# A change to a kernel

A Trainium2 kernel in raw Bass. Each change is traced through the code before it is run; then its result is given, and at the end why.

## The inputs

From the reference program:

~~~python
D_MODEL = 1024
BATCH = 1
SEQ = 512
DEPTH = 2
CONV_GROUPS = 8
CONV_GROUP_DIM = 64
CONV_DIM = CONV_GROUPS * CONV_GROUP_DIM
CONV_WIDTH = 3
GLA_HEADS = 4
GLA_DK = 64
GLA_DV = 128
GLA_RANK = 16
GLA_TAU = 16.0
GLA_CHUNK = 64
SWA_HEADS = 8
SWA_KV_HEADS = 2
SWA_HEAD_DIM = 64
SWA_WINDOW = 128
SWA_BLOCK = 128
ROPE_THETA = 500000.0
ROPE_DIM = SWA_HEAD_DIM // 4
N_BRANCHES = 3
BRANCH_WIDTH = 512
D_FF = 4 * D_MODEL
NORM_EPS = 1e-6
SPLITS = (CONV_DIM, CONV_DIM, CONV_DIM,
          GLA_HEADS * GLA_DK, GLA_HEADS * GLA_DK, GLA_HEADS * GLA_DV, GLA_HEADS * GLA_DV, GLA_RANK,
          SWA_HEADS * SWA_HEAD_DIM, SWA_KV_HEADS * SWA_HEAD_DIM, SWA_KV_HEADS * SWA_HEAD_DIM,
          N_BRANCHES * D_MODEL)
N_IN = sum(SPLITS)
kernel_name = "hybrid_conv_gla_swa_parallel_gated"
_drawn_inputs = setup_inputs
def setup_inputs(seed: int = 0) -> dict:
    key = jax.random.key(seed)
    ks = jax.random.split(key, 20)
    f32 = jnp.float32
    nrm = lambda k, shape, scale: jax.random.normal(k, shape, f32) * scale
    x = jax.random.normal(ks[0], (BATCH, SEQ, D_MODEL), f32)
    positions = jnp.broadcast_to(jnp.arange(SEQ, dtype=jnp.int32)[None, :], (BATCH, SEQ))
    return {
        "x": x,
        "positions": positions,
        "norm1_w": 1.0 + nrm(ks[1], (DEPTH, D_MODEL), 0.02),
        "w_in": nrm(ks[2], (DEPTH, D_MODEL, N_IN), D_MODEL ** -0.5),
        "conv_w": nrm(ks[3], (DEPTH, CONV_WIDTH, CONV_DIM), CONV_WIDTH ** -0.5),
        "conv_b": nrm(ks[4], (DEPTH, CONV_DIM), 0.02),
        "gla_wa2": nrm(ks[5], (DEPTH, GLA_RANK, GLA_HEADS * GLA_DK), GLA_RANK ** -0.5),
        "gla_ba": nrm(ks[6], (DEPTH, GLA_HEADS * GLA_DK), 0.1),
        "gla_onorm_w": 1.0 + nrm(ks[7], (DEPTH, GLA_DV), 0.02),
        "q_norm_w": 1.0 + nrm(ks[8], (DEPTH, SWA_HEAD_DIM), 0.02),
        "k_norm_w": 1.0 + nrm(ks[9], (DEPTH, SWA_HEAD_DIM), 0.02),
        "sinks": nrm(ks[10], (DEPTH, SWA_HEADS), 0.5),
        "w_branch": nrm(ks[11], (DEPTH, N_BRANCHES, BRANCH_WIDTH, D_MODEL), BRANCH_WIDTH ** -0.5),
        "w_o": nrm(ks[12], (DEPTH, D_MODEL, D_MODEL), D_MODEL ** -0.5),
        "norm2_w": 1.0 + nrm(ks[13], (DEPTH, D_MODEL), 0.02),
        "w_up": nrm(ks[14], (DEPTH, D_MODEL, D_FF), D_MODEL ** -0.5),
        "w_down": nrm(ks[15], (DEPTH, D_FF, D_MODEL), D_FF ** -0.5),
    }
def setup_inputs(seed=0):
    import zlib
    import numpy as np
    out = dict(_drawn_inputs(seed))
    spreads = {}
    factors = {'conv_b': 4.375,
     'gla_ba': 2.973,
     'gla_onorm_w': 6.801,
     'q_norm_w': 8.0,
     'k_norm_w': 8.0,
     'sinks': 56.848}
    for name, (base, spread) in spreads.items():
        noise = np.random.default_rng([zlib.crc32(name.encode()), seed]).standard_normal(out[name].shape)
        drawn = base * np.exp(spread * noise) if base else spread * noise
        out[name] = __import__('jax').numpy.asarray(drawn.astype(out[name].dtype))
    for name, factor in factors.items():
        out[name] = (out[name] * factor).astype(out[name].dtype)
    return out
~~~

## The kernel

This version passes the check below. Parts that the changes do not touch are left out, as marked.

~~~python
import concourse.bass as bass
from concourse import mybir
from contextlib import ExitStack
import numpy as np
D_MODEL, SEQ, DEPTH = 1024, 512, 2
P = 128
KT = D_MODEL // P
TT = SEQ // P
CONV_DIM, GLA_HEADS, GLA_DK, GLA_DV, GLA_RANK, GLA_CHUNK = 512, 4, 64, 128, 16, 64
SWA_HEADS, SWA_KV, SWA_DIM = 8, 2, 64
N_BRANCH, BRANCH_W, D_FF = 3, 512, 4096
BK = BRANCH_W // P
# ... lines 13 to 19 left out
SLAB_COLS = 256
KVA_COLS = 256
QUARTERS = 4
SPLIT = 4
# ... lines 24 to 39 stand in the diff
UNIT = {u: i for i, u in enumerate(LAYER)}
UNITS = len(LAYER)
def step_of(word):
    return word.rstrip("0123456789"), int("0" + word[len(word.rstrip("0123456789")):])
def pieces_of(word):
    unit, _, some = word.partition(".")
    whole = range(TT) if step_of(unit)[0] in TOKEN_KINDS else range(2)
    return unit, [int(c) for c in some] if some else list(whole)
# ... lines 48 to 56 left out
cb2 +gate3 PV6 PT7 +br0 cb3 gate0 PV7 +br1 gate1 +br2 gate2 gate3""".split()
DVE_ORDER = """+gk1 UT0 UT1 UT2 UT3 RN +kva0 NROW gk0 +kva1 +kva2 gk1 +kva3 +sq0 +sq1 +sq2 kva0 kva1 kva2 kva3 +sq3 AT +gv0 ZA ZB
+gv1 sq0 sq1 sq2 sq3 +gv2 X0 +gv3 QS +gr0 QM +gr1 X1 QR +gr2 ATT0 +gr3 ATT1 SC0 +cx0 SM0 SC1 KV0 SM1 +cx1 KV1 PV0 +cx2
# ... lines 60 to 92 stand in the diff
    elif UNIT[_u] % 2:
        SLAB[_u] = SLAB[LAYER[UNIT[_u] - 1]]
    else:
        SLAB[_u] = len(set(SLAB.values()))
SLABS = len(set(SLAB.values()))
ACC_BANKS = {}
for _u in LAYER:
    _kind, _i = step_of(_u)
# ... lines 101 to 106 stand in the diff
            ACC_BANKS[f"p{_i // 2}"] = [0, 1] if _even else [2, 3]
    elif _kind == "up":
        ACC_BANKS[_u] = [(_i % 8 + 2 * (_i // 8 % 2)) % 4]
    elif _kind in ("gq", "gk"):
        ACC_BANKS[_u] = [_i + 2 * (_kind == "gk")]
    else:
        ACC_BANKS[_u] = [_i % 4]
# ... lines 114 to 124 left out
def add_fills(layer, words):
    for word in words:
        FILL[layer, word] = len(FILL)
for _l in range(DEPTH):
    for _word in PE_ORDER:
        _name = pieces_of(_word)[0]
        _kind, _i = step_of(_name)
        if _name in UNIT or (_kind == "UT" and _l == 0):
            continue
        if _kind in ("KV", "SC", "ZA", "ATT", "GO"):
            add_fills(_l, [f"{_word}a", f"{_word}b"])
        elif _kind == "PT":
# ... lines 137 to 143 stand in the diff
X_RIGHT = TT
PC = dict(cw=0, cb=12, ba=16, on=18, qn=19, kn=19 + SWA_DIM, sink=19 + 2 * SWA_DIM)
# ... lines 146 to 155 left out
def hybrid_trunk(nc, x, x_cols, positions, params, w_in, gla_wa2, w_branch, w_o, w_up, w_down, norms, consts, gmask, out):
# ... lines 157 to 159 left out
    with ctx:
        TILE = 2048
        BASE = -(-nc.sbuf_base // 64) * 64
        def at(name, tile, shape, dt=f32, extra=0):
            return nc.alloc_sbuf_tensor_at(name, [P] + shape, dt, offset=BASE + tile * TILE + extra)
        x_tok = at("x_tokens", 0, [TT, D_MODEL])
# ... lines 166 to 168 left out
        raw4 = [at(f"raw_branch{i}", 24 + 4 * i, [BK, 2 * SLAB_COLS]) for i in range(2)]
        raw_kv = [at(f"raw_kv{i}", 24 + 4 * i, [BK, KVA_COLS]) for i in range(2)]
        wh = [at(f"wh{i}", 32 + 2 * i, [KT, P], f32r) for i in range(SPLIT)]
        wl = [at(f"wl{i}", 40 + 2 * i, [KT, P], f32r) for i in range(SPLIT)]
        wh_rows = [at(f"wh_rows{i}", 32 + 2 * i, [2, SEQ], f32r) for i in range(SPLIT)]
        wl_rows = [at(f"wl_rows{i}", 40 + 2 * i, [2, SEQ], f32r) for i in range(SPLIT)]
        yh = at("yh", 48, [12, SEQ], f32r)
        yl = at("yl", 60, [12, SEQ], f32r)
# ... lines 177 to 184 left out
        kin = at("gla_k_in", 64, [2, SEQ])
        gaT = at("gla_a", 66, [SEQ])
# ... lines 187 to 196 stand in the diff
        pT = at("probs_keys", 91, [2, 4, P])
        th = [at(f"gla_gate_tanh{i}", 93 + i, [SEQ]) for i in range(2)]
        yo = [at(f"gla_o{i}", (104, 93)[i], [2, GLA_HEADS, P]) for i in range(2)]
        T3 = at("temps", 95, [3, SEQ])
        T = [T3[:, i, :] for i in range(3)]
# ... lines 202 to 208 stand in the diff
        h11 = [at("hidden_11_hi", 56, [BK, 2 * P], f32r), at("hidden_11_lo", 58, [BK, 2 * P], f32r)]
        h2 = [at("hidden_12_22_hi", 60, [BK, SEQ], f32r), at("hidden_12_22_lo", 52, [BK, SEQ], f32r)]
        hs = [at("hidden_sums_hi", 70, [BK, 3, 2 * P], f32r), at("hidden_sums_lo", 64, [BK, 3, 2 * P], f32r)]
        hd = [at("hidden_diff_hi", 78, [BK, 2 * P], f32r), at("hidden_diff_lo", 76, [BK, 2 * P], f32r)]
        hs_sum = at("hidden_sums", 64, [BK, 3, 2 * P])
        hd_sum = at("hidden_diff", 76, [BK, 2 * P])
# ... lines 215 to 221 stand in the diff
            t = nc.alloc_sbuf_tensor_at(name, [P] + shape, dt, offset=BASE + o)
            o += -(-4 * int(np.prod(shape)) // 64) * 64
# ... lines 224 to 227 left out
        wa2 = nc.alloc_sbuf_tensor_at("wa2", [GLA_RANK, 256], f32, offset=BASE + o)
# ... lines 229 to 267 left out
        down_full = [sem(f"down_full{i}") for i in range(PAIRS)]
        down_free = [sem(f"down_free{i}") for i in range(PAIRS)]
        sum_3_full = [sem(f"sum_3_full{i}") for i in range(PAIRS)]
        sum_1_full = [sem(f"sum_1_full{i}") for i in range(PAIRS)]
        sum_2_full = [sem(f"sum_2_full{i}") for i in range(PAIRS)]
        sum_4_full = [sem(f"sum_4_full{i}") for i in range(PAIRS)]
        acc_free = [sem(f"acc_free{i}") for i in range(4)]
        bank_free = [sem(f"bank_free{i}") for i in range(4)]
        (par_free, hi_done, lo_done, unit_done, tile_done, bank_full, ready0, rs_ready, a_ready, ga_ready,
         z_biased, softplus_ready, b_ready, gla_exps, gla_qk, kva_read, sq_sq, sq_summed, v_ready, gr_tanh, rg_ready,
         kendT_ready, att_ready, states_ready, yo_sq, yo_summed, ytok_ready, gla_hi, ygla_ready, q_roped, qT_ready,
# ... lines 279 to 292 stand in the diff
        def ahead(l, u):
            n = unit_at(l, u) + AHEAD
# ... lines 295 to 301 stand in the diff
            return (l * SLABS + SLAB[u]) // 2 + 1
# ... lines 303 to 316 stand in the diff
            if kind == "br":
                return raw4[slot][:, :, i % 4 * P:i % 4 * P + P]
# ... lines 319 to 328 left out
        def done(engine, l, u):
            engine.wait_ge(unit_done, unit_at(l, u) + 1 + UNIT_CREDIT)
            b = ACC_BANKS[u][0]
            return acc[b], acc_free[b]
        def tile_ready(engine, l, key, t):
            banks = ACC_BANKS[key]
            if t < len(banks) - 1:
                engine.wait_ge(tile_done, l * TILES + TILE_OF[key] + t + 1)
# ... lines 337 to 346 stand in the diff
            sp.dma_start(cst[:, 0:CC["scan"]], consts[:, 0:CC["scan"]]).then_inc(in_full, 16)
            def load(l, u, source, into=None):
                slot = SLAB[u] % 2
                sp.wait_ge(raw_free[slot], slab_count(l, u))
                sp.dma_start(raw[slot][:] if into is None else into, source).then_inc(raw_full[slot], 16)
            def rows(w, l, first, k, col, n):
                return w[l, first:first + k * P, col:col + n].rearrange("(k p) n -> p k n", p=P)
# ... lines 354 to 372 left out
            for l in range(DEPTH):
# ... lines 374 to 379 left out
                sp.wait_ge(par_free, l + 1)
                sp.dma_start(raw_ga[:], rows(w_in, l, 0, KT, COL["ga"], GLA_RANK)).then_inc(par_full, 16)
                sp.dma_start(par[:], params[l]).then_inc(par_full, 16)
                sp.dma_start(wa2[:], gla_wa2[l]).then_inc(par_full, 16)
                if l == 0:
# ... lines 385 to 409 stand in the diff
                cols = slice(half * SEQ, (half + 1) * SEQ)
                sp.dma_start(out[0, t * P:(t + 1) * P, cols], x_tok[:, t, cols]).then_inc(out_full, 16)
            sp.wait_ge(out_full, 16 * 2 * TT)
        @block.tensor
        def _(pe):
            pe.sem_inc(unit_done, UNIT_CREDIT)
# ... lines 416 to 424 left out
            def unit(l, u, right, pieces=(0, 1), ready=None, ready_at=None, gate=None, back=False):
                n, slot, a = k_tiles(u), unit_at(l, u) % SPLIT, acc[ACC_BANKS[u][0]]
                order = [(k + n // 2) % n if back else k for k in range(n)]
                if 0 in pieces:
                    if l == 0 and u in FIRST:
                        pe.wait_ge(first_lo, FIRST.index(u) + 1)
                    else:
                        pe.wait_ge(lo_done, unit_at(l, u) + 1)
                    open_acc(l, u)
                elif l == 0 and u in FIRST:
                    pe.wait_ge(lo_done, unit_at(l, u) + 1)
                if gate is not None:
                    gate()
                for at_k in range(n // 2 * pieces[0], n // 2 * (pieces[-1] + 1)):
                    k = order[at_k]
                    if ready is not None:
                        pe.wait_ge(ready, ready_at(k))
                    right_h, right_l = right(k)
                    nc.tensor.matmul(a[:], wh[slot][:, k, :], right_h, start=at_k == 0, stop=False)
                    nc.tensor.matmul(a[:], wh[slot][:, k, :], right_l, start=False, stop=False)
                    last = nc.tensor.matmul(a[:], wl[slot][:, k, :], right_h, start=False, stop=at_k == n - 1)
                if 1 in pieces:
                    last.then_inc(unit_done, 1)
            def token_unit(l, u, left_h, left_l, tiles=range(TT), ready=None, ready_at=None):
                kind, part = step_of(u)
                cols = KVA_COLS + GLA_RANK if kind == "kva" else 2 * SLAB_COLS
                h, lo = wh_rows[unit_at(l, u) % SPLIT], wl_rows[unit_at(l, u) % SPLIT]
                if tiles[0] == 0:
                    pe.wait_ge(lo_done, unit_at(l, u) + 1)
                    if ready is not None:
                        pe.wait_ge(ready, ready_at(2 * part + 1))
                for t in tiles:
                    if part == 0:
                        open_acc(l, kind, t)
                    s = slice(t * P, (t + 1) * P)
                    for row in range(2):
                        k = 2 * part + row
                        to = acc[t][:, 0:cols]
                        nc.tensor.matmul(to, left_h[:, k, s], h[:, row, 0:cols], start=k == 0, stop=False)
                        nc.tensor.matmul(to, left_l[:, k, s], h[:, row, 0:cols], start=False, stop=False)
                        last = nc.tensor.matmul(to, left_h[:, k, s], lo[:, row, 0:cols], start=False, stop=k == KT - 1)
                    if part == 3 and t < TT - 1:
                        last.then_inc(tile_done, 1)
# ... lines 468 to 482 stand in the diff
                    to = acc[ACC_BANKS[key][t]]
                    for row in range(2):
# ... lines 485 to 492 stand in the diff
                    if t == 1:
                        last.then_inc(unit_done, 1)
                    elif pair == 1:
                        last.then_inc(tile_done, 1)
            def u_tile(k):
                return uh[:, k, :], ul[:, k, :]
            def transposed_x(l, name, ready, count):
                b = open_bank(l, name)
                pe.wait_ge(ready, count)
                k = step_of(name)[1]
                for t in range(TT):
                    last = nc.tensor.transpose(b[:, t * P:(t + 1) * P], x_tok[:, t, k * P:(k + 1) * P], ident)
                last.then_inc(bank_full, 1)
            def rows(l, name, ready, source):
                b = open_bank(l, name)
                pe.wait_ge(ready, l + 1)
                for t in range(TT):
                    last = nc.tensor.transpose(b[:, t * P:(t + 1) * P], source[:, t:t + 1].broadcast_to([P, P]), ident)
                last.then_inc(bank_full, 1)
            for _ in range(WARM):
                nc.tensor.matmul(bank[3][:, 0:P], T[0][:, 0:P], T[0][:, 0:P], start=True, stop=True)
            for l in range(DEPTH):
# ... lines 515 to 662 left out
                    gates(g, 4)
# ... lines 664 to 676 stand in the diff
        @block.scalar
        def _(act):
# ... lines 679 to 683 left out
            def filled(l, name):
                f = FILL[l, name]
# ... lines 686 to 699 stand in the diff
                if u.startswith("kva"):
                    act.wait_ge(par_full, (l + 1) * 16 * PARAM_DMAS)
                    nc.scalar.activation(split_ga(True, u, l), raw_ga_view(u), ACT.Copy)
                nc.scalar.activation(split_view(True, u, l), raw_view(u), ACT.Copy).then_inc(hi_done, 1)
# ... lines 704 to 735 left out
            for l in range(DEPTH):
# ... lines 737 to 752 left out
                        a, _ = tile_ready(act, l, "kva", i)
# ... lines 754 to 760 left out
                        a, _ = tile_ready(act, l, "sq", i)
# ... lines 762 to 765 left out
                        a, free = tile_ready(act, l, "gv", i)
# ... lines 767 to 769 left out
                        a, _ = tile_ready(act, l, "gr", i)
# ... lines 771 to 860 left out
                for word in ACT_LATE:
# ... lines 862 to 871 left out
                    elif kind == "UT":
# ... lines 873 to 880 stand in the diff
                        nc.scalar.drain()
                        nc.scalar.activation(hid[:, k, :], hid[:, k, :], ACT.Square).then_inc(hid_val, 1)
                    elif kind == "hh":
                        if k < BK:
                            nc.scalar.activation(h11[0][:, k, :], hid[:, k, 0:2 * P], ACT.Copy).then_inc(hid_hi, 1)
                        else:
                            nc.scalar.activation(h2[0][:, k - BK, :], hid[:, k, :], ACT.Copy).then_inc(hid_hi, 1)
                    elif kind == "dh":
                        act.wait_ge(diff_val, l * QUARTERS + i + 1)
                        nc.scalar.activation(hd[0][:], hd_sum[:], ACT.Copy).then_inc(diff_hi, 1)
                    elif kind == "sh":
                        act.wait_ge(sums_val, l * QUARTERS * BK + i + 1)
                        nc.scalar.activation(hs[0][:, i % BK], hs_sum[:, i % BK], ACT.Copy).then_inc(sums_hi, 1)
# ... lines 894 to 924 stand in the diff
            V = nc.vector
# ... lines 926 to 935 left out
            def split_low(l, u):
                dve.wait_ge(hi_done, unit_at(l, u) + 1)
                if u.startswith("kva"):
# ... lines 939 to 945 stand in the diff
                    split_low(*ahead(l, u))
            def norm_low(l, name, second):
                k = step_of(name)[1]
                col = (l + DEPTH * second) * KT + k
                dve.wait_ge(u_hi, u_count(l, second, k))
# ... lines 951 to 1024 left out
            for l in range(DEPTH):
                for word in DVE_ORDER:
# ... lines 1027 to 1223 left out
                    elif kind == "PV":
# ... lines 1225 to 1227 left out
                        for odd in range(2):
                            r = slice(SWA_DIM * odd, SWA_DIM * (odd + 1))
                            at_y = (r, slice(8 + 2 * half, 10 + 2 * half), slice(n * P, (n + 1) * P))
                            last = V.tensor_tensor(yl[at_y], b[r, 2 * odd * P:(2 * odd + 2) * P].rearrange("p (j c) -> p j c", j=2),
                                                   yh[at_y].bitcast(f32), ALU.subtract)
# ... lines 1233 to 1238 stand in the diff
                                           op0=ALU.mult, op1=ALU.subtract).then_inc(mx_ready, 1)
                for g in range(N_BRANCH):
                    final = g == N_BRANCH - 1
                    for half in range(2):
                        first = 8 * g + 4 * half
# ... lines 1244 to 1250 left out
                        for i in range(first, first + 4):
# ... lines 1252 to 1256 left out
                            V.scalar_tensor_tensor(out=T[i % 2], in0=gt[:, i % 4, :], scalar=1.0, in1=a[:],
                                                   op0=ALU.add, op1=ALU.mult).then_inc(free, 1)
                            V.drain()
                            V.tensor_tensor(mixed[:, i % 8, :], mixed[:, i % 8, :], T[i % 2], ALU.add)
                            if final:
                                V.drain().then_inc(mixed_done, 1)
                                if i % 4:
# ... lines 1264 to 1271 stand in the diff
                                                  op0=ALU.mult, op1=ALU.add)
                def down_sums(q, place, t):
                    i, last = PRODUCT[place], q == QUARTERS - 1
                    a, free = tile_ready(dve, l, f"p{PRODUCTS * q + place}", t)
                    if i in (1, 5, 6):
                        row, half = {1: (0, 0), 5: (0, 1), 6: (1, 0)}[i]
# ... lines 1278 to 1291 left out
                def fold(i):
                    g1, g6, g5, g7 = (g[:] for g in gsum)
# ... lines 1294 to 1297 left out
                    else:
                        row, half, part = {0: (0, 0, g1), 2: (0, 1, g6), 4: (1, 1, g7), 5: (1, 0, g7),
# ... lines 1300 to 1305 stand in the diff
                    if kind[0] == "+":
# ... lines 1307 to 1322 stand in the diff
                        if l < DEPTH - 1:
# ... lines 1324 to 1368 left out
    half = ROPE_HALF
    c[:, CC["scan"]:CC["scan"] + SEQ] = np.arange(SEQ) % GLA_CHUNK != 0
    key = np.arange(2 * P)[None, :]
# ... lines 1372 to 1390 left out
        np.broadcast_to(sinks, (DEPTH, P, SWA_HEADS))], axis=2)
# ... lines 1392 to 1406 left out
~~~

## The check

Each version is built for the chip and then run in the instruction-level simulator with its race detector on. The run must end, and the outputs must be finite and agree with the reference within bounds. A version can fail by a data race, a semaphore race, a deadlock, NaN or inf, wrong values, a read of memory that it has not written, or a refusal by the build. The simulator fills memory that was never written with NaN and refuses most reads of bytes that still belong to an earlier tile.

## Change 1, to the kernel above

~~~diff
--- before.py
+++ after.py
@@ -24,16 +24,20 @@
 AHEAD = 3
 FIRST = ("gq0", "gq1")
 WARM = 12
-TOKEN_KINDS = ("kva", "sq", "gv", "gr", "wa", "wb")
+TOKEN_KINDS = ("kva", "sq", "gv", "gr")
+BLOCK_KINDS = ("wo", "dn")
 PRODUCTS = 7
 PRODUCT = (4, 0, 5, 2, 3, 1, 6)
 PLACE = [PRODUCT.index(i) for i in range(PRODUCTS)]
+W_PRODUCT = (0, 1, 4, 5, 2, 3, 6)
+W_PLACE = [W_PRODUCT.index(i) for i in range(PRODUCTS)]
+USES = QUARTERS + 1
 PAIRS = 2
 PROJ = ([f"gq{i}" for i in range(2)] + [f"gk{i}" for i in range(2)]
         + [f"{kind}{i}" for kind in ("kva", "sq", "gv", "gr", "cx", "cc", "cb") for i in range(4)])
 GATES = [f"{kind}{8 * g + 4 * half + i}" for g in range(N_BRANCH) for half in range(2)
          for kind in ("gate", "br") for i in range(4)]
-W_O = [f"{kind}{i}" for kind in ("wa", "wb") for i in range(4)]
+W_O = [f"wo{i}" for i in range(PRODUCTS * PAIRS)]
 MLP = [u for q in range(QUARTERS) for u in [f"up{8 * q + i}" for i in range(8)]
        + [f"dn{14 * q + i}" for i in range(PRODUCTS * PAIRS)]]
 LAYER = PROJ + GATES + W_O + MLP
@@ -60,33 +64,34 @@
 gr0 SC2 gr1 gr2 SC3 gr3 +cx3 SM2 GO0 SM3 cx0 GO1 OS YG0 cx1 YG1 +cc0 +cc1 cx2 +cc2 PV1 PV2 cx3 +cc3 SC4 cc0 ct0 SM4
 SC5 +cb0 YT0 +cb1 cc1 PV3 SM5 cc2 +cb2 YT1 cc3 SC6 +cb3 YT2 PV4 SM6 cv0 +gate0 YT3 ct1 SC7 cl0 ct2 SM7 PV5 cv1 cv2
 +gate1 +gate2 cl1 ct3 +gate3 PV6 cv3 cl2 +br0 cl3 gate0 PV7 gate1 +br1 gate2 +br2 gate3""".split()
-PE_LATE = """wa0 wa1 wa2 wa3 wb0.01 V0 V1 V2 V3 wb0.23 wb1 wb2 wb3 up0.0 V4 V5 V6 V7 up1.0 up2.0 up3.0 up0.1 up1.1 up2.1 up3.1 up4
-up5 up6 up7 dn0 dn1 dn2 dn3 dn4 dn5 dn6 dn7 dn8 dn9 dn10 dn11 dn12 dn13 up8 up9 up10 up11 up12 up13 up14 up15 dn14
-dn15 dn16 dn17 dn18 dn19 dn20 dn21 dn22 dn23 dn24 dn25 dn26 dn27 up16 up17 up18 up19 up20 up21 up22 up23 dn28 dn29
-dn30 dn31 dn32 dn33 dn34 dn35 dn36 dn37 dn38 dn39 dn40 dn41 up24 up25 up26 up27 up28 up29 up30 up31 dn42 dn43 dn44
-dn45 dn46 dn47 dn48 dn49 dn50 dn51 dn52 dn53 UT4 UT5 UT6 UT7 dn54 dn55""".split()
-ACT_LATE = """+wa3 +wb0 +wb1 V0 +wb2 +wb3 V1 V2 V3 +up0 +up1 sq0 +up2 V4 V5 sq1 V6 +up3 V7 sq2 sq3 +up4 rl0 rl1 hh0 +up5 +up6 rl2
-hh1 hh2 rl3 +up7 dh0 rl4 +dn0 hh3 sh0 hh4 rl5 +dn1 hh5 rl6 sh1 +dn2 hh6 rl7 +dn3 sh2 sh3 +dn4 +dn5 hh7 +dn6 +dn7 +dn8
-+dn9 +dn10 +dn11 +dn12 +dn13 +up8 +up9 +up10 +up11 rl8 hh8 +up12 rl9 rl10 hh9 +up13 hh10 +up14 rl11 +up15 hh11 dh1
-rl12 +dn14 hh12 sh4 +dn15 rl13 hh13 rl14 sh5 +dn16 sh6 rl15 +dn17 +dn18 sh7 hh14 +dn19 +dn20 hh15 +dn21 +dn22 +dn23
-+dn24 +dn25 +dn26 +dn27 +up16 +up17 +up18 +up19 rl16 +up20 hh16 rl17 rl18 hh17 hh18 +up21 +up22 +up23 rl19 hh19 dh2
-rl20 +dn28 sh8 hh20 +dn29 rl21 sh9 rl22 hh21 +dn30 hh22 rl23 +dn31 +dn32 sh10 +dn33 sh11 +dn34 +dn35 +dn36 +dn37 +dn38
-+dn39 hh23 +dn40 +dn41 +up24 +up25 +up26 rl24 +up27 hh24 rl25 hh25 +up28 +up29 +up30 rl26 rl27 hh26 +up31 hh27 dh3
-rl28 +dn42 hh28 sh12 rl29 +dn43 hh29 sh13 +dn44 rl30 hh30 sh14 rl31 +dn45 hh31 sh15 +dn46 +dn47 +dn48 +dn49 +dn50
-+dn51 +dn52 +dn53 +dn54 +dn55 +gq0 UT4 +gq1 UT5 UT6 +gk0 UT7""".split()
-DVE_LATE = """+wa3 ra0 +wb0 ra1 +wb1 ra2 ra3 V0 +wb2 +wb3 V1 +up0 V2 +up1 V3 rb0 rb1 rb2 +up2 rb3 +up3 V4 V5 V6 V7 +up4 RM hl0 +up5
-+up6 df0 +up7 hl1 hl2 dl0 su0 +dn0 hl3 hl4 su1 +dn1 hl5 su2 +dn2 sl0 sl1 su3 hl6 +dn3 sl2 rs0 +dn4 rs1 sl3 +dn5 +dn6
-rs2 +dn7 rs3 +dn8 rs5 rs4 +dn9 rs6 rs7 hl7 +dn10 +dn11 rs8 +dn12 rs9 +dn13 rs10 +up8 +up9 +up10 +up11 rs11 rs13 hl8
-rs12 +up12 +up13 hl9 df1 hl10 +up14 +up15 dl1 su4 +dn14 hl11 +dn15 sl4 hl12 su5 hl13 su6 +dn16 sl5 sl6 su7 +dn17 +dn18
-rs15 rs14 +dn19 sl7 +dn20 rs16 rs17 hl14 rs18 +dn21 rs19 +dn22 hl15 +dn23 +dn24 rs21 rs20 rs22 +dn25 +dn26 rs23 +dn27
-+up16 rs24 rs25 rs27 +up17 rs26 +up18 +up19 hl16 +up20 hl17 hl18 +up21 +up22 df2 +up23 hl19 dl2 su8 sl8 +dn28 su9
-+dn29 su10 sl9 hl20 hl21 hl22 +dn30 su11 +dn31 sl10 +dn32 rs29 +dn33 rs28 sl11 rs30 +dn34 +dn35 rs31 rs33 rs32 +dn36
-+dn37 +dn38 rs35 rs34 +dn39 hl23 rs36 +dn40 rs37 +dn41 rs38 +up24 +up25 rs39 +up26 fo7 rs41 +up27 rs40 +up28 fo6 hl24
-+up29 +up30 hl25 df3 +up31 hl26 hl27 dl3 su12 +dn42 hl28 sl12 su13 +dn43 sl13 +dn44 su14 hl29 hl30 sl14 su15 +dn45
-hl31 sl15 rs42 rs43 +dn46 +dn47 rs44 rs45 fo1 +dn48 +dn49 rs46 +dn50 +dn51 rs47 rs49 +dn52 +dn53 rs48 fo3 fo4 fo2 rs50
-rs51 +dn54 fo0 +dn55 UT4 +gq0 rs52 UT5 UT6 rs53 UT7 +gq1 fo5 rs54 rs55 +gk0""".split()
+PE_LATE = """wo0 wo1 wo2 wo3 wo4 wo5 wo6 wo7 wo8 wo9 wo10 wo11 wo12 V4 V5 V6 V7 wo13 up0.0 V0 V1 V2 V3 up1.0 up2.0 up3.0 up0.1
+up1.1 up2.1 up3.1 up4 up5 up6 up7 dn0 dn1 dn2 dn3 dn4 dn5 dn6 dn7 dn8 dn9 dn10 dn11 dn12 dn13 up8 up9 up10 up11 up12
+up13 up14 up15 dn14 dn15 dn16 dn17 dn18 dn19 dn20 dn21 dn22 dn23 dn24 dn25 dn26 dn27 up16 up17 up18 up19 up20 up21
+up22 up23 dn28 dn29 dn30 dn31 dn32 dn33 dn34 dn35 dn36 dn37 dn38 dn39 dn40 dn41 up24 up25 up26 up27 up28 up29 up30
+up31 dn42 dn43 dn44 dn45 dn46 dn47 dn48 dn49 dn50 dn51 dn52 dn53 UT4 UT5 UT6 UT7 dn54 dn55""".split()
+ACT_LATE = """+wo3 wh0 +wo4 wh1 +wo5 wh2 +wo6 wh3 +wo7 +wo8 +wo9 +wo10 +wo11 +wo12 +wo13 +up0 V4 V5 V6 V7 +up1 sq0 +up2 V0 V1 V2 V3
+sq1 sq2 sq3 +up3 +up4 rl0 rl1 hh0 +up5 +up6 rl2 hh1 hh2 rl3 +up7 dh0 rl4 +dn0 hh3 sh0 hh4 rl5 +dn1 hh5 rl6 sh1 +dn2
+hh6 rl7 +dn3 sh2 sh3 +dn4 +dn5 hh7 +dn6 +dn7 +dn8 +dn9 +dn10 +dn11 +dn12 +dn13 +up8 +up9 +up10 +up11 rl8 hh8 +up12 rl9
+rl10 hh9 +up13 hh10 +up14 rl11 +up15 hh11 dh1 rl12 +dn14 hh12 sh4 +dn15 rl13 hh13 rl14 sh5 +dn16 sh6 rl15 +dn17 +dn18
+sh7 hh14 +dn19 +dn20 hh15 +dn21 +dn22 +dn23 +dn24 +dn25 +dn26 +dn27 +up16 +up17 +up18 +up19 rl16 +up20 hh16 rl17 rl18
+hh17 hh18 +up21 +up22 +up23 rl19 hh19 dh2 rl20 +dn28 sh8 hh20 +dn29 rl21 sh9 rl22 hh21 +dn30 hh22 rl23 +dn31 +dn32
+sh10 +dn33 sh11 +dn34 +dn35 +dn36 +dn37 +dn38 +dn39 hh23 +dn40 +dn41 +up24 +up25 +up26 rl24 +up27 hh24 rl25 hh25 +up28
++up29 +up30 rl26 rl27 hh26 +up31 hh27 dh3 rl28 +dn42 hh28 sh12 rl29 +dn43 hh29 sh13 +dn44 rl30 hh30 sh14 rl31 +dn45
+hh31 sh15 +dn46 +dn47 +dn48 +dn49 +dn50 +dn51 +dn52 +dn53 +dn54 +dn55 +gq0 UT4 +gq1 UT5 UT6 +gk0 UT7""".split()
+DVE_LATE = """+wo3 ws wl0 wr0 +wo4 wr1 wl1 +wo5 wl2 wr2 +wo6 wr3 wf0 wl3 +wo7 wr4 wr5 +wo8 wr6 wr7 +wo9 +wo10 wr8 wr9 wf1 +wo11 wf2
+wf3 +wo12 wr10 wr11 wf4 +wo13 V4 V5 V6 V7 +up0 wr12 wr13 +up1 V0 V1 V2 V3 +up2 +up3 RM +up4 hl0 +up5 +up6 df0 +up7 hl1
+hl2 dl0 su0 +dn0 hl3 hl4 su1 +dn1 hl5 su2 +dn2 sl0 sl1 su3 hl6 +dn3 sl2 rs0 +dn4 rs1 sl3 +dn5 +dn6 rs2 +dn7 rs3 +dn8
+rs5 rs4 +dn9 rs6 rs7 hl7 +dn10 +dn11 rs8 +dn12 rs9 +dn13 rs10 +up8 +up9 +up10 +up11 rs11 rs13 hl8 rs12 +up12 +up13 hl9
+df1 hl10 +up14 +up15 dl1 su4 +dn14 hl11 +dn15 sl4 hl12 su5 hl13 su6 +dn16 sl5 sl6 su7 +dn17 +dn18 rs15 rs14 +dn19 sl7
++dn20 rs16 rs17 hl14 rs18 +dn21 rs19 +dn22 hl15 +dn23 +dn24 rs21 rs20 rs22 +dn25 +dn26 rs23 +dn27 +up16 rs24 rs25 rs27
++up17 rs26 +up18 +up19 hl16 +up20 hl17 hl18 +up21 +up22 df2 +up23 hl19 dl2 su8 sl8 +dn28 su9 +dn29 su10 sl9 hl20 hl21
+hl22 +dn30 su11 +dn31 sl10 +dn32 rs29 +dn33 rs28 sl11 rs30 +dn34 +dn35 rs31 rs33 rs32 +dn36 +dn37 +dn38 rs35 rs34
++dn39 hl23 rs36 +dn40 rs37 +dn41 rs38 +up24 +up25 rs39 +up26 fo7 rs41 +up27 rs40 +up28 fo6 hl24 +up29 +up30 hl25 df3
++up31 hl26 hl27 dl3 su12 +dn42 hl28 sl12 su13 +dn43 sl13 +dn44 su14 hl29 hl30 sl14 su15 +dn45 hl31 sl15 rs42 rs43
++dn46 +dn47 rs44 rs45 fo1 +dn48 +dn49 rs46 +dn50 +dn51 rs47 rs49 +dn52 +dn53 rs48 fo3 fo4 fo2 rs50 rs51 +dn54 fo0
++dn55 UT4 +gq0 rs52 UT5 UT6 rs53 UT7 +gq1 fo5 rs54 rs55 +gk0""".split()
 SLAB = {}
-for _u in PROJ + GATES + W_O + [u for u in MLP if u.startswith("up")]:
+for _u in PROJ + GATES + [u for u in MLP if u.startswith("up")]:
     _kind, _i = step_of(_u)
     if _kind == "br":
         SLAB[_u] = SLAB[_u[:2] + str(_i - _i % 4)] if _i % 4 else len(set(SLAB.values()))
@@ -101,6 +106,9 @@
     if _kind in TOKEN_KINDS:
         if _i == 0:
             ACC_BANKS[_kind] = [0, 1, 2, 3]
+    elif _kind == "wo":
+        if _i % 2 == 0:
+            ACC_BANKS[f"w{_i // 2}"] = [0, 1] if _i // 2 % 2 == 0 else [2, 3]
     elif _kind == "dn":
         if _i % 2 == 0:
             _even = (_i // 14 + (0, 1, 0, 1, 0, 1, 0)[_i % 14 // 2]) % 2 == 0
@@ -137,7 +145,7 @@
             add_fills(_l, [f"{_word}cur"] if _i % TT == 0 else [f"{_word}prev", f"{_word}cur"])
         else:
             add_fills(_l, [_word])
-    add_fills(_l, [f"V{k}" for k in range(KT)])
+    add_fills(_l, [f"V{(k + KT // 2) % KT}" for k in range(KT)])
     if _l < DEPTH - 1:
         add_fills(_l + 1, [f"UT{k}" for k in range(KT // 2, KT)])
 X_TILES = [(0, 1), (2, 1), (1, 1), (3, 1), (0, 0), (1, 0), (2, 0), (3, 0)]
@@ -187,10 +195,16 @@
         qt = at("swa_qk_tokens", 67, [TT, HEADS_Q, SWA_DIM])
         rg = [at(f"gla_gate{t}", (54, 55, 64, 65)[t], [GLA_HEADS, P]) for t in range(TT)]
         mixed = at("mixed", 72, [KT, SEQ])
+        ws = [(at("mixed_21_lo", 72, [BK, SEQ], f32r)[:, :, 2 * P:], at("mixed_diff_hi", 56, [BK, SEQ], f32r)[:, :, 0:2 * P]),
+              (at("mixed_12_lo", 76, [BK, SEQ], f32r)[:, :, 0:2 * P], at("mixed_s4_hi", 56, [BK, SEQ], f32r)[:, :, 2 * P:]),
+              (at("mixed_11_lo", 72, [BK, SEQ], f32r)[:, :, 0:2 * P], at("mixed_s2_hi", 68, [BK, SEQ], f32r)[:, :, 0:2 * P]),
+              (at("mixed_22_lo", 76, [BK, SEQ], f32r)[:, :, 2 * P:], at("mixed_s1_hi", 68, [BK, SEQ], f32r)[:, :, 2 * P:])]
+        m11, m12, m21, m22 = (mixed[:, BK * half:BK * half + BK, 2 * P * row:2 * P * row + 2 * P] for row in range(2) for half in range(2))
+        ws_sum = (m21, m12, m11, m22)
         vt = at("gla_v_tokens", 72, [TT, SEQ])
         attm = at("gla_att", 76, [GLA_HEADS, TT, P])
         sm = [at(f"probs{i}", 80 + 2 * i, [4, 2 * P]) for i in range(2)]
-        gt = at("gate_tanh", 84, [4, SEQ])
+        gt = at("gate_tanh", 80, [4, SEQ])
         sq = at("swa_q", 84, [4, SEQ])
         kd = at("swa_k", 88, [SEQ])
         vd = at("swa_v", 90, [TT, SWA_KV, SWA_DIM])
@@ -202,7 +216,7 @@
         rs_sq = T[2]
         rot = at("rope_rotated", 95, [TT, HEADS_Q, 2 * ROPE_HALF])
         sqo = [at(f"squares_o{i}", 95 + i, [2, 2, P]) for i in range(2)]
-        rs = at("rsqrt_rows", 99, [SEQ])
+        rs = at("rsqrt_rows", 94, [SEQ])
         sqr = at("squares", 104, [2, SEQ])
         cu = at("conv_u", 100, [4, SEQ])
         hid = at("hidden", 48, [KT, SEQ])
@@ -215,7 +229,7 @@
         gsum = [at(f"product_sums{i}", (80, 82, 92, 94)[i], [2, SEQ]) for i in range(4)]
         junk = at("squares_x", 70, [D_MODEL])
         down = [at(f"raw_down{i}", (84, 98)[i], [2, 2, 2 * SEQ]) for i in range(PAIRS)]
-        conv = [at(f"conv_taps{i}", (98, 94)[i], [SEQ]) for i in range(2)]
+        conv = [at(f"conv_taps{i}", (98, 99)[i], [SEQ]) for i in range(2)]
         o = 106 * TILE
         def after(name, shape, dt=f32):
             nonlocal o
@@ -279,14 +293,14 @@
          conv_val, conv_hi, yconv_ready, pv_hi, yswa_ready, scores_ready, exps_ready, den_ready,
          probs_ready, pprev_ready, pcur_ready, gate_scaled, gate_ready, mixed_done, mx_hi, mx_ready, x_upd,
          x_summed, u_hi, u_ready, hid_val, hid_hi, hid_ready, sums_val, sums_hi, sums_ready, diff_val, diff_hi,
-         diff_ready, angle_ready, sines_ready, first_full, first_hi, first_lo) = map(sem, """
+         diff_ready, ws_val, ws_hi, ws_ready, angle_ready, sines_ready, first_full, first_hi, first_lo) = map(sem, """
          par_free hi_done lo_done unit_done tile_done bank_full ready0 rs_ready a_ready ga_ready
          z_biased softplus_ready b_ready gla_exps gla_qk kva_read sq_sq sq_summed v_ready gr_tanh rg_ready
          kendT_ready att_ready states_ready yo_sq yo_summed ytok_ready gla_hi ygla_ready q_roped qT_ready
          conv_val conv_hi yconv_ready pv_hi yswa_ready scores_ready exps_ready den_ready
          probs_ready pprev_ready pcur_ready gate_scaled gate_ready mixed_done mx_hi mx_ready x_upd
          x_summed u_hi u_ready hid_val hid_hi hid_ready sums_val sums_hi sums_ready diff_val diff_hi
-         diff_ready angle_ready sines_ready first_full first_hi first_lo""".split())
+         diff_ready ws_val ws_hi ws_ready angle_ready sines_ready first_full first_hi first_lo""".split())
         UNIT_CREDIT = SPLIT
         def unit_at(l, u):
             return l * UNITS + UNIT[u]
@@ -295,7 +309,7 @@
             return (n // UNITS, LAYER[n % UNITS]) if n < DEPTH * UNITS else None
         def by_rows(u):
             kind, _ = step_of(u)
-            return kind in TOKEN_KINDS or kind == "dn"
+            return kind in TOKEN_KINDS or kind in BLOCK_KINDS
         def k_tiles(u):
             return BK if step_of(u)[0] == "br" else KT
         def slab_count(l, u):
@@ -303,14 +317,17 @@
         def slab_ends(u):
             kind, i = step_of(u)
             return i % 4 == 3 if kind == "br" else UNIT[u] % 2 == 1
-        def down_block(i, pair):
-            product, d = PRODUCT[i % PRODUCTS], down[pair]
+        def use_of(l, u):
+            kind, i = step_of(u)
+            return (l * USES, W_PRODUCT[i // 2]) if kind == "wo" else (l * USES + 1 + i // 14, PRODUCT[i % 14 // 2])
+        def down_block(u):
+            product, d = use_of(0, u)[1], down[step_of(u)[1] % 2]
             row, col = ((0, 0), (1, 0), (0, 1), (0, 0), (0, 1), (1, 1), (0, 1))[product]
             return d[:, :, row, col * SEQ:(col + 1) * SEQ]
         def raw_view(u):
             kind, i = step_of(u)
-            if kind == "dn":
-                return down_block(i // 2, i % 2)
+            if kind in BLOCK_KINDS:
+                return down_block(u)
             slot = SLAB[u] % 2
             if kind in TOKEN_KINDS:
                 return (raw_kv if kind == "kva" else raw4)[slot][:, i % 2 * 2:i % 2 * 2 + 2, :]
@@ -337,10 +354,11 @@
             elif len(banks) == TT:
                 engine.wait_ge(unit_done, unit_at(l, key + "3") + 1 + UNIT_CREDIT)
             else:
-                engine.wait_ge(unit_done, unit_at(l, f"dn{2 * int(key[1:]) + 1}") + 1 + UNIT_CREDIT)
+                kind = {"w": "wo", "p": "dn"}[key[0]]
+                engine.wait_ge(unit_done, unit_at(l, f"{kind}{2 * int(key[1:]) + 1}") + 1 + UNIT_CREDIT)
             return acc[banks[t]], acc_free[banks[t]]
         def u_count(l, second, k):
-            return (2 * l + second) * KT + (k if second else (k + KT // 2) % KT) + 1
+            return (2 * l + second) * KT + (k + KT // 2) % KT + 1
         block = ctx.enter_context(nc.Block())
         @block.sync
         def _(sp):
@@ -385,25 +403,26 @@
                     sp.dma_start(cst[:, CC["scan"]:], consts[:, CC["scan"]:]).then_inc(masks_full, 16)
                 for u in PROJ[4::2]:
                     project(l, u)
+                def blocks_in(use, pair, w):
+                    sp.wait_ge(down_free[pair], l * USES + use + 1)
+                    block = w.rearrange("(h k p) n -> k p h n", h=2, p=P)
+                    for k in range(2):
+                        sp.dma_start(down[pair][:, k], block[2 * pair + k]).then_inc(down_full[pair], 16)
                 for g in range(N_BRANCH):
                     for half in range(2):
+                        if g == 1:
+                            blocks_in(0, half, w_o[l])
                         first = 8 * g + 4 * half
                         for i in range(first, first + 4, 2):
                             load(l, f"gate{i}", rows(w_in, l, 0, KT, COL["gates"] + i * P, SLAB_COLS))
                         load(l, f"br{first}", w_branch[l, g, :, half * SEQ:(half + 1) * SEQ].rearrange(
                             "(k p) n -> p k n", p=P), raw4[SLAB[f"br{first}"] % 2][:])
-                for u in W_O[::2]:
-                    kind, i = step_of(u)
-                    load(l, u, rows(w_o, l, i * 2 * P, BK, SEQ * (kind == "wb"), SEQ), raw4[SLAB[u] % 2][:])
                 for q in range(QUARTERS):
                     for i in range(8 * q, 8 * q + 8, 2):
                         load(l, f"up{i}", rows(w_up, l, 0, KT, i * P, SLAB_COLS))
                         pair = i % 8 // 2 - 1
                         if pair in range(PAIRS):
-                            sp.wait_ge(down_free[pair], l * QUARTERS + q + 1)
-                            for k in range(2):
-                                block = w_down[l, q * D_MODEL:(q + 1) * D_MODEL, :].rearrange("(h k p) n -> k p h n", h=2, p=P)
-                                sp.dma_start(down[pair][:, k], block[2 * pair + k]).then_inc(down_full[pair], 16)
+                            blocks_in(q + 1, pair, w_down[l, q * D_MODEL:(q + 1) * D_MODEL])
             for n in range(2 * TT):
                 t, half = X_TILES[n]
                 sp.wait_ge(x_upd, 16 * (DEPTH - 1) + 8 + n + 1)
@@ -468,15 +487,21 @@
                 if tiles[-1] == TT - 1:
                     last.then_inc(unit_done, 1)
             def product(l, u, tiles):
-                q, place, pair = step_of(u)[1] // 14, step_of(u)[1] % 14 // 2, step_of(u)[1] % 2
-                i, key = PRODUCT[place], f"p{PRODUCTS * q + place}"
-                n = l * QUARTERS + q
+                kind, number = step_of(u)
+                pair, i = number % 2, use_of(l, u)[1]
+                key = f"{'w' if kind == 'wo' else 'p'}{number // 2}"
+                n = l * QUARTERS + number // 14
                 h, lo = wh_rows[unit_at(l, u) % SPLIT], wl_rows[unit_at(l, u) % SPLIT]
                 if tiles[0] == 0:
                     pe.wait_ge(lo_done, unit_at(l, u) + 1)
-                    ready, first = ((hid_ready, 8 * n), (hid_ready, 8 * n + 4), (sums_ready, 4 * n), (sums_ready, 4 * n),
-                                    (diff_ready, 4 * n), (sums_ready, 4 * n), (hid_ready, 8 * n + 4))[i]
-                    pe.wait_ge(ready, first + 2 * pair + 2)
+                    if kind == "wo" and i in (0, 1, 6):
+                        pe.wait_ge(mx_ready, l * 8 + 2 * pair + 2 + (4 if i else 0))
+                    elif kind == "wo":
+                        pe.wait_ge(ws_ready, l * 4 + {4: 1, 5: 2, 2: 3, 3: 4}[i])
+                    else:
+                        ready, first = ((hid_ready, 8 * n), (hid_ready, 8 * n + 4), (sums_ready, 4 * n), (sums_ready, 4 * n),
+                                        (diff_ready, 4 * n), (sums_ready, 4 * n), (hid_ready, 8 * n + 4))[i]
+                        pe.wait_ge(ready, first + 2 * pair + 2)
                 for t in tiles:
                     if pair == 0:
                         open_acc(l, key, t)
@@ -485,8 +510,14 @@
                         k = 2 * pair + row
                         s = slice(t * P, (t + 1) * P)
                         s22 = slice(2 * P + t * P, 2 * P + (t + 1) * P)
-                        left = [(h11[z][:, k, s], h2[z][:, k, s], hs[z][:, k, 1, s], hs[z][:, k, 0, s], hd[z][:, k, s],
-                                 hs[z][:, k, 2, s], h2[z][:, k, s22])[i] for z in range(2)]
+                        if kind == "wo" and i in (0, 1, 6):
+                            at_y = BK * (i != 0) + k, (s22 if i == 6 else s)
+                            left = [z[:, at_y[0], at_y[1]] for z in (yh, yl)]
+                        elif kind == "wo":
+                            left = [ws[{4: 0, 5: 1, 2: 2, 3: 3}[i]][z][:, k, s] for z in (1, 0)]
+                        else:
+                            left = [(h11[z][:, k, s], h2[z][:, k, s], hs[z][:, k, 1, s], hs[z][:, k, 0, s], hd[z][:, k, s],
+                                     hs[z][:, k, 2, s], h2[z][:, k, s22])[i] for z in range(2)]
                         nc.tensor.matmul(to[:], left[0], h[:, row, :], start=k == 0, stop=False)
                         nc.tensor.matmul(to[:], left[1], h[:, row, :], start=False, stop=False)
                         last = nc.tensor.matmul(to[:], left[0], lo[:, row, :], start=False, stop=k == BK - 1)
@@ -664,13 +695,11 @@
                 for step in PE_LATE:
                     word, pieces = pieces_of(step)
                     kind, i = step_of(word)
-                    if kind in ("wa", "wb"):
-                        token_unit(l, word, yh, yl, pieces, mx_ready, lambda k: l * 8 + k + 1)
-                    elif kind == "V":
-                        transposed_x(l, word, x_upd, 16 * l + (4 if i < KT // 2 else 8))
+                    if kind == "V":
+                        transposed_x(l, word, x_upd, 16 * l + (8 if i < KT // 2 else 4))
                     elif kind == "up":
-                        unit(l, word, u_tile, pieces, u_ready, lambda k: u_count(l, 1, k))
-                    elif kind == "dn":
+                        unit(l, word, u_tile, pieces, u_ready, lambda k: u_count(l, 1, k), back=True)
+                    elif kind in BLOCK_KINDS:
                         product(l, word, pieces)
                     elif l < DEPTH - 1:
                         transposed_x(l + 1, word, x_upd, 16 * l + 8 + X_RIGHT)
@@ -686,14 +715,13 @@
                 act.wait_ge(bank_full, f + 1)
                 return bank[f % 4], bank_free[f % 4]
             def split_high(l, u):
-                if u.startswith("dn"):
-                    number = step_of(u)[1]
-                    q, i, pair = number // 14, PRODUCT[number % 14 // 2], number % 2
+                if step_of(u)[0] in BLOCK_KINDS:
+                    n, i = use_of(l, u)
+                    pair = step_of(u)[1] % 2
                     if i in (0, 1, 5):
-                        act.wait_ge(down_full[pair], (l * QUARTERS + q + 1) * 32)
+                        act.wait_ge(down_full[pair], (n + 1) * 32)
                     else:
-                        act.wait_ge({2: sum_2_full, 3: sum_1_full, 4: sum_3_full, 6: sum_4_full}[i][pair],
-                                    16 * (l * QUARTERS + q + 1))
+                        act.wait_ge({2: sum_2_full, 3: sum_1_full, 4: sum_3_full, 6: sum_4_full}[i][pair], 16 * (n + 1))
                 else:
                     act.wait_ge(raw_full[SLAB[u] % 2], 16 * slab_count(l, u))
                 act.wait_ge(unit_done, unit_at(l, u) + 1)
@@ -873,8 +901,11 @@
                         if l < DEPTH - 1:
                             norm_high(l + 1, word, 0)
                     elif kind == "sq":
-                        act.wait_ge(x_upd, 16 * l + 4 + i + 1)
+                        act.wait_ge(x_upd, 16 * l + (4, 4, 6, 8)[i])
                         square_sum(i)
+                    elif kind == "wh":
+                        act.wait_ge(ws_val, l * 4 + 4)
+                        nc.scalar.activation(ws[i][1], ws_sum[i], ACT.Copy, scale=0.5).then_inc(ws_hi, 1)
                     elif kind == "rl":
                         a, free = done(act, l, f"up{i}")
                         nc.scalar.activation(hid[:, k, :], a[:], ACT.Relu).then_inc(free, 1)
@@ -894,31 +925,32 @@
         @block.gpsimd
         def _(pool):
             for l in range(DEPTH):
-                for q in range(QUARTERS):
-                    n = l * QUARTERS + q
+                for use in range(USES):
+                    n = l * USES + use
+                    w = w_o[l] if use == 0 else w_down[l, (use - 1) * D_MODEL:use * D_MODEL]
+                    places, name, base = (W_PLACE, "wo", 0) if use == 0 else (PLACE, "dn", 14 * (use - 1))
                     def blocks(pair):
                         d = down[pair]
                         return d[:, :, 0, 0:SEQ], d[:, :, 0, SEQ:], d[:, :, 1, 0:SEQ], d[:, :, 1, SEQ:]
                     def top(pair, half):
-                        first = q * D_MODEL + 2 * pair * P
-                        return w_down[l, first:first + 2 * P, half * SEQ:(half + 1) * SEQ].rearrange("(k p) n -> p k n", p=P)
-                    def split_by(place, pair):
-                        pool.wait_ge(lo_done, unit_at(l, f"dn{14 * q + 2 * place + pair}") + 1)
+                        return w[2 * pair * P:(2 * pair + 2) * P, half * SEQ:(half + 1) * SEQ].rearrange("(k p) n -> p k n", p=P)
+                    def split_by(product, pair):
+                        pool.wait_ge(lo_done, unit_at(l, f"{name}{base + 2 * places[product] + pair}") + 1)
                     for pair in range(PAIRS):
                         b11, b12, b21, b22 = blocks(pair)
                         pool.wait_ge(down_full[pair], (n + 1) * 32)
                         pool.dma_start(b12, b22, accum_op=ALU.add).then_inc(sum_3_full[pair], 16)
                     for pair in range(PAIRS):
                         b11, b12, b21, b22 = blocks(pair)
-                        split_by(PLACE[4], pair)
+                        split_by(4, pair)
                         pool.dma_start(b12, top(pair, 0), accum_op=ALU.add).then_inc(sum_2_full[pair], 16)
                     for pair in range(PAIRS):
                         b11, b12, b21, b22 = blocks(pair)
-                        split_by(PLACE[0], pair)
+                        split_by(0, pair)
                         pool.dma_start(b11, top(pair, 1), accum_op=ALU.add).then_inc(sum_1_full[pair], 16)
                     for pair in range(PAIRS):
                         b11, b12, b21, b22 = blocks(pair)
-                        split_by(PLACE[2], pair)
+                        split_by(2, pair)
                         pool.dma_start(b12, b21, accum_op=ALU.add).then_inc(sum_4_full[pair], 16)
         @block.vector
         def _(dve):
@@ -939,7 +971,7 @@
                     V.tensor_tensor(split_ga(False, u, l), raw_ga_view(u), split_ga(True, u, l).bitcast(f32), ALU.subtract)
                 V.tensor_tensor(split_view(False, u, l), raw_view(u), split_view(True, u, l).bitcast(f32),
                                 ALU.subtract).then_inc(lo_done, 1)
-                if not u.startswith("d") and slab_ends(u):
+                if step_of(u)[0] not in BLOCK_KINDS and slab_ends(u):
                     V.drain().then_inc(raw_free[SLAB[u] % 2], 1)
             def split_ahead(l, u):
                 if ahead(l, u):
@@ -1233,6 +1265,8 @@
                         last.then_inc(free, 1)
                         V.drain().then_inc(yswa_ready, 1)
                 V.drain().then_inc(par_free, 1)
+                for pair in range(PAIRS):
+                    V.drain().then_inc(down_free[pair], 1)
                 def mixed_low(d):
                     dve.wait_ge(mx_hi, l * 8 + d + 1)
                     V.scalar_tensor_tensor(out=yl[:, d, :], in0=mixed[:, d, :], scalar=0.5, in1=yh[:, d, :].bitcast(f32),
@@ -1264,8 +1298,6 @@
                                     mixed_low(i % 8 - 1)
                                 split_ahead(l, f"br{i}")
                 mixed_low(KT - 1)
-                for pair in range(PAIRS):
-                    V.drain().then_inc(down_free[pair], 1)
                 def scaled_into_x(row, t, half, part, factor=rsq2):
                     x_at = x_tok[:, 2 * row + t, half * SEQ:(half + 1) * SEQ]
                     return V.scalar_tensor_tensor(out=x_at, in0=part, scalar=factor[:, 2 * row + t:2 * row + t + 1], in1=x_at,
@@ -1300,6 +1332,35 @@
                                            6: (0, 1, g5), 7: (1, 1, g5)}[i]
                         for t in range(2):
                             scaled_into_x(row, t, half, part[:, t, :], rsq2_minus if i == 5 else rsq2)
+                def into_x(row, t, half, part, op=ALU.add):
+                    x_at = x_tok[:, 2 * row + t, half * SEQ:(half + 1) * SEQ]
+                    return V.tensor_tensor(x_at, x_at, part, op)
+                def branch_sums(place, t):
+                    i = W_PRODUCT[place]
+                    g1, g6, _, g7 = (g[:, t, :] for g in gsum)
+                    a, free = tile_ready(dve, l, f"w{place}", t)
+                    if i == 2:
+                        V.tensor_tensor(g6, a[:], g1, ALU.subtract).then_inc(free, 1)
+                    elif i in (0, 4):
+                        V.tensor_copy(g7 if i else g1, a[:]).then_inc(free, 1)
+                    elif i == 3:
+                        into_x(0, t, 1, a[:])
+                        into_x(1, t, 1, a[:]).then_inc(free, 1)
+                        V.drain().then_inc(x_upd, 2)
+                    else:
+                        row, half = {1: (0, 0), 5: (0, 1), 6: (1, 0)}[i]
+                        into_x(row, t, half, a[:]).then_inc(free, 1)
+                        if i == 6:
+                            V.drain().then_inc(x_upd, 2)
+                def branch_fold(i):
+                    g1, g6, _, g7 = (g[:] for g in gsum)
+                    if i == 1:
+                        V.tensor_tensor(g7, g7, g6, ALU.add)
+                    else:
+                        row, half, part, op = {0: (0, 0, g1, ALU.add), 2: (0, 1, g6, ALU.add), 3: (1, 1, g7, ALU.add),
+                                               4: (1, 0, g7, ALU.subtract)}[i]
+                        for t in range(2):
+                            into_x(row, t, half, part[:, t, :], op)
                 for word in DVE_LATE:
                     kind, i = step_of(word)
                     V.drain()
@@ -1307,16 +1368,26 @@
                         u = word[1:]
                         if not u.startswith("g"):
                             split_low(l, u)
-                            if u.startswith("dn") and i % 14 >= 12 and i < 14 * (QUARTERS - 1):
+                            if u.startswith("wo") and i >= 12 or u.startswith("dn") and i % 14 >= 12 and i < 14 * (QUARTERS - 1):
                                 V.drain().then_inc(down_free[i % 2], 1)
                         elif l < DEPTH - 1:
                             split_low(l + 1, u)
-                    elif kind in ("ra", "rb"):
-                        half = int(kind == "rb")
-                        a, free = tile_ready(dve, l, ("wa", "wb")[half], i)
-                        x_at = x_tok[:, i, half * SEQ:(half + 1) * SEQ]
-                        V.tensor_tensor(x_at, a[:], x_at, ALU.add).then_inc(free, 1)
-                        V.drain().then_inc(x_upd, 1)
+                    elif kind == "ws":
+                        V.tensor_tensor(m22, m21, m22, ALU.subtract)
+                        V.tensor_tensor(m21, m21, m11, ALU.subtract)
+                        V.drain()
+                        V.tensor_tensor(m11, m11, m22, ALU.subtract)
+                        V.drain()
+                        V.tensor_tensor(m12, m12, m11, ALU.subtract)
+                        V.drain().then_inc(ws_val, 4)
+                    elif kind == "wl":
+                        dve.wait_ge(ws_hi, l * 4 + i + 1)
+                        V.scalar_tensor_tensor(out=ws[i][0], in0=ws_sum[i], scalar=0.5, in1=ws[i][1].bitcast(f32),
+                                               op0=ALU.mult, op1=ALU.subtract).then_inc(ws_ready, 1)
+                    elif kind == "wr":
+                        branch_sums(i // 2, i % 2)
+                    elif kind == "wf":
+                        branch_fold(i)
                     elif kind == "V":
                         norm_low(l, word, 1)
                     elif kind == "UT":
~~~

### Trace

1. Hunks in order.
 - Constants: `W_O` becomes 14 block units `wo0..wo13`, with `W_PRODUCT`, `USES=5`.
 - Late orders: `wa/wb/ra/rb` go; `wo, wh, ws, wl, wr, wf` come; `V4..V7` precede `V0..V3`.
 - `SLAB` loses `W_O`; `ACC_BANKS` gains `w0..w6`; the V fill order rotates.
 - Buffers: `ws` at tiles 72, 76, 56, 68; `gt` 84 to 80; `rs` 99 to 94; `conv_taps[1]` 94 to 99.
 - Semaphores `ws_val, ws_hi, ws_ready`; helpers `use_of`, `down_block`, `tile_ready`, `u_count`.
 - SP loads `w_o` into `down` at g == 1; PE `product` serves both kinds; ACT `split_high`, `sq` waits, `wh`; Pool loops over 5 uses.
 - DVE: `down_free` moves ahead of the gates; new `branch_sums`, `branch_fold`.

2. Is the seven-product algebra right? `ws` computes m22=A21-A22, m21=A21-A11, m11=A11-A21+A22, m12=A12-m11. Pool makes b12=B12+B22 (product 4), then +B11 (2), b11=B11+B12 (3), then b12+=B21 (6). Expansion gives C11=P0+P1, C12=P2-P0+P5+P3, C22=P4+P2-P0+P3, C21=P6-(P4+P2-P0). `branch_sums` sets g6=P2-P0, fold 1 sets g7=P4+g6, fold 4 subtracts g7. All four match, and the 0.5 sits in the `wh`/`wl` splits as in `mixed_low`.

3. Do the in-place sums race? `V.tensor_tensor(m22, m21, m22, ...)` reads m21, and the next line itself reads m21 and overwrites it in place; drains separate the later reads. ACT waits `ws_val` at 4l+4, DVE `wl` i waits `ws_hi` 4l+i+1, and PE waits 4l+{1,2,3,4} for products 4, 5, 2, 3. `wl0..wl3` occur in that order. The low parts land exactly on their own sums. Closed.

4. Does the high part at 56..59 and 68..71 overwrite something live? That is `yh[8..11]` and `yl[8..11]`. `ws_val` follows the last `mixed_low`, hence DVE's consumption of every `br` accumulator. Products read only yh/yl 0..7 besides `ws`. `junk` at 70..71 overlaps `ws[2]`, `ws[3]`; `sq0` waits x_upd 16l+4, reached by `wr11`, which waits for unit `wo11`, the last reader. Closed.

5. Are x_upd counts and contents right? wr10, wr11 (product 3) add 2 each, wr12, wr13 (product 6) 2 each: 8 per layer. At 4 the right half has P5 (wr6, wr7), wf2, wf3 and P3, so `V4..V7` read finished columns. At 6 tile 2 has wf4 and wr12; at 8 tile 3. `sq` waits (4, 4, 6, 8) fit.

6. Do slots and `down` counts hold? Slabs: 16 for PROJ, 18 for GATES, 16 for up, total 50, even, so slot parity survives layer 1. `down_free` gets 1 after the PVs, 1 at wo12/wo13, and 3 from dn: 5, matching `l * USES + use + 1`. `down_full` rises 32 per use against `(n + 1) * 32`. Pool waits on `places[product]`, which resolves to the right unit. These close.

7. Does the early load into `down[0]` (84..91) and `down[1]` (98..105) meet live data? `down_free` comes after DVE's last PV, so PE has finished with q, k, v and pT; conv buffers are past their `cl` words. `gt` now occupies 80..83, the bytes of `sm`. PE's order is `PT7 gate0.1`, so DVE's `done` wait for gate0, ahead of its write to `gt`, follows PT7, whose transposes were PE's last reads of `sm`. The later `gsum[0..1]` writes follow DVE's own reads of `gt`. Closed.

8. `rs` at tile 94, 2048 bytes: who else writes it? `th = [at(f"gla_gate_tanh{i}", 93 + i, [SEQ]) ...]` puts `th[1]` at exactly tile 94. `yo` is at `(104, 93)[i], [2, GLA_HEADS, P]`, 4096 bytes, so `yo[1]` is 93..94. Neither line is in the diff. The old occupant of 94 was `conv_taps[1]`, used after both; the old `rs` at 99 overlapped neither.

9. Is `rs` live across those writes? DVE_ORDER gives `NROW gk0`, the row fill that PE's `rows` prepares, then `gr0 ... gr1 ... gr3`, `GO0 ... GO1`, then `cx, cc, cb` and the gates. Gates are feature-major (512 tokens on the free axis), and the projected x reaches the split before the row scale (`RN`/`NROW` are separate words, with a `gate_scaled` semaphore), so gate accumulators need a token row. The bodies that write and read `rs`, `th`, `yo` are left out. The printed names place the row's write at NROW and its use after gr and GO. Nothing printed refills it: NROW occurs once per layer, and the fill bank rotates away. The row would then hold the tanh or a GLA output when conv and gates scale.

10. Race or wrong values? The `th[1]` writes come from ACT at gr1 and gr3, long after gk0 and gk1 in DVE order; ACT's wait for those tiles rests on DVE's later split increments. DVE's own gr words consume the tanh before the conv words. The writes therefore look ordered, and the overwritten values are finite.

11. Remaining places. Accumulators alternate [0,1], [2,3]; `up0` opens bank 0 after w6, whose `wr12`/`wr13` follow `+up0` with no reverse wait, so no cycle appears. PE's `V4..V7` before `wo13` need wr11, which needs only wo11 and earlier splits. Fill order V4 first agrees with all three lists, and `back=True` with `u_count`. No illegal operand appears: PSUM reads are one per DVE instruction.

12. Weighing: the products, sums and loads close. The shared tile 94 is certain in address and very probably overlapping in lifetime, though the hidden bodies could shorten `rs`. The forecast is finite but wrong outputs, with a race on the same tile the lesser possibility.

Verdict before the run: it gives wrong values (chance of passing: 36 in 100).

### Result

The version read memory that it had not written, or went out of bounds.

~~~text
RuntimeError: Attempt to read data for sbuf tensor rsqrt_rows_117 (id: 74) accessed memory that's potentially conflicting with
  - gla_o1_112 (line 172, 
~~~

## Trying a fix

Steps 8 and 9 found this address overlap: `rsqrt_rows_117` is refused because `gla_o1_112`, at tiles 93 and 94, took its bytes; the message is cut after line 172. One repair is to clear tile 94 of both `yo[1]` and `th[1]`, while `rs` stays outside `down`.

~~~diff
--- before.py
+++ after.py
@@ -210,6 +210,6 @@
         vd = at("swa_v", 90, [TT, SWA_KV, SWA_DIM])
         pT = at("probs_keys", 91, [2, 4, P])
-        th = [at(f"gla_gate_tanh{i}", 93 + i, [SEQ]) for i in range(2)]
-        yo = [at(f"gla_o{i}", (104, 93)[i], [2, GLA_HEADS, P]) for i in range(2)]
+        th = [at(f"gla_gate_tanh{i}", (93, 99)[i], [SEQ]) for i in range(2)]
+        yo = [at(f"gla_o{i}", (104, 98)[i], [2, GLA_HEADS, P]) for i in range(2)]
         T3 = at("temps", 95, [3, SEQ])
         T = [T3[:, i, :] for i in range(3)]
@@ -230,5 +230,5 @@
         junk = at("squares_x", 70, [D_MODEL])
         down = [at(f"raw_down{i}", (84, 98)[i], [2, 2, 2 * SEQ]) for i in range(PAIRS)]
-        conv = [at(f"conv_taps{i}", (98, 99)[i], [SEQ]) for i in range(2)]
+        conv = [at(f"conv_taps{i}", (93, 99)[i], [SEQ]) for i in range(2)]
         o = 106 * TILE
         def after(name, shape, dt=f32):
~~~

Tile 94 then holds only `rs` until the late `gsum[3]`. `yo[1]` takes 98 and 99, its second half sharing with `th[1]` and `conv[1]` as it shared before the change. `conv[0]` moves to 93, after the last `th[0]` read. `down_free` follows `YT3`, so the early load into 98..105 should be ordered. The risks are a left-out buffer at 98, or a second fault hidden behind this read; no space total changes. Chance of passing: 77 in 100.

The patched version passed the check.

The run confirms that the read of `rs` is no longer refused and that the check finds no second fault behind it; the patched version was not run on a chip. The patch cures the fault by address alone, adds no wait and keeps the early `w_o` load. No run tested the `th[1]` move or the `conv[0]` move alone, so neither is proven necessary. That `th[0]` has been read before `conv[0]` is written rests on left-out bodies. So does the claim that `yo[1]` and `th[1]` have been read before the early load of `down[1]`.

## Why change 1 failed

A buffer at a fixed address owns its bytes from its fill to its last read. Here the check refused a read of `rs` over bytes that `gla_o1` also holds. Before the change `rs` was protected by its place at 99: in the printed lines it shared that tile with `raw_down1` alone, which was loaded only among the `up` slabs, after the gate loads.

The code fixes these addresses, so a chip would likely scale by GLA output values (not run).

The trace in hindsight. Steps 8 and 9 found the fault. Step 12 went wrong over its form, and step 10 led to it by weighing only a race or wrong values. Step 10 said "the overwritten values are finite", and step 12 forecast finite but wrong outputs, assuming the run would go on to the output comparison. The stated check says the simulator "refuses most reads of bytes that still belong to an earlier tile", and it likewise refused a read under the name `rs` of bytes taken by `gla_o1`, so the run stopped first. That rule was available before the run.

Step 9 put all the `cx` words after `GO1`, but in the printed `DVE_ORDER` `cx0` stands between `GO0` and `GO1`; the later conv words and the gates still follow, so the finding stands. Step 9's account of why the row is still needed was an inference; the message confirms a read of `rs` that conflicts with `gla_o1`. The printed part of the message does not show whether `gla_gate_tanh1`, also on 94, was listed, and the patched version moved both at once.

Step 8 did not ask why `rs` left 99: step 7's early load of `down[1]` covers that tile, so putting `rs` back would likely have met that load. Step 8 also named `conv_taps[1]` as the old occupant of 94 and left out `gsum[3]`, 4096 bytes on 94..95 before and after the change. Its printed uses are in the late words, so it does not alter the finding.

To carry over. When a fixed-address buffer moves, list every tensor on its new bytes with its size, and check that none of their writes falls between the buffer's fill and its last read, and that none of the buffer's writes falls between their fill and last read; in this simulator most reads through one name of bytes since taken by another are refused before outputs are compared.
